# A change to a kernel

A Trainium2 kernel in raw Bass. Each change is traced through the code before it is run; then its result is given, and at the end why.

## The inputs

From the reference program:

~~~python
D_MODEL = 2048
BATCH = 1
SEQ = 512
DEPTH = 2
DEC_BATCH = 8
DEC_SEQ = 1
PAST_LEN = 4096
PAGE_SIZE = 128
HEAD_DIM = 128
H_HG = 4
H_ML = 6
H_RT = 6
W_HG = H_HG * HEAD_DIM
W_ML = H_ML * HEAD_DIM
W_RT = H_RT * HEAD_DIM
D_MIX = W_HG + W_ML + W_RT
CONV_W = 4
HG_CHUNK = 16
CHUNK = 64
ROPE_BASE = 10000.0
EPS = 1e-6
COL_SIZES = (W_HG, W_HG, W_HG,
             W_ML, W_ML, W_ML, H_ML, H_ML,
             W_RT, W_RT, W_RT,
             D_MIX)
N_IN = sum(COL_SIZES)
kernel_name = 'hymba_hgrn2_mlstm_retnet_step'
_drawn_inputs = setup_inputs
def setup_inputs(seed: int = 0) -> dict:
    key = jax.random.key(seed)
    ks = jax.random.split(key, 24)
    def nrm(k, shape, s):
        return s * jax.random.normal(k, shape, dtype=jnp.float32)
    return {
        'x_prompt': nrm(ks[0], (BATCH, SEQ, D_MODEL), 1.0),
        'x_sample': nrm(ks[1], (DEC_BATCH, DEC_SEQ, D_MODEL), 1.0),
        'state_hgrn': nrm(ks[2], (DEPTH, DEC_BATCH, H_HG, HEAD_DIM, HEAD_DIM), 0.5),
        'state_mlstm_C': nrm(ks[3], (DEPTH, DEC_BATCH, H_ML, HEAD_DIM, HEAD_DIM), 0.5),
        'state_mlstm_n': nrm(ks[4], (DEPTH, DEC_BATCH, H_ML, HEAD_DIM), 0.5),
        'state_mlstm_m': nrm(ks[5], (DEPTH, DEC_BATCH, H_ML), 1.0),
        'state_mlstm_conv': nrm(ks[6], (DEPTH, DEC_BATCH, CONV_W - 1, 2 * W_ML), 1.0),
        'state_ret': nrm(ks[7], (DEPTH, DEC_BATCH, H_RT, HEAD_DIM, HEAD_DIM), 0.5),
        'c_prompt': nrm(ks[8], (BATCH, D_MODEL), 1.0),
        'c_sample': nrm(ks[9], (DEC_BATCH, D_MODEL), 1.0),
        'g_norm': 1.0 + nrm(ks[10], (DEPTH, D_MODEL), 0.02),
        'w_ada': nrm(ks[11], (DEPTH, D_MODEL, 3 * D_MODEL), 0.5 * D_MODEL ** -0.5),
        'b_ada': nrm(ks[12], (DEPTH, 3 * D_MODEL), 0.02),
        'w_in': nrm(ks[13], (DEPTH, D_MODEL, N_IN), D_MODEL ** -0.5),
        'hgrn_lb': nrm(ks[14], (DEPTH, W_HG), 1.0),
        'mlstm_conv_w': nrm(ks[15], (DEPTH, CONV_W, 2 * W_ML), CONV_W ** -0.5),
        'mlstm_conv_b': nrm(ks[16], (DEPTH, 2 * W_ML), 0.02),
        'mlstm_b_i': nrm(ks[17], (DEPTH, H_ML), 0.1),
        'mlstm_b_f': jnp.linspace(3.0, 6.0, H_ML, dtype=jnp.float32)[None, :] + nrm(ks[18], (DEPTH, H_ML), 0.1),
        'mlstm_skip': 1.0 + nrm(ks[19], (DEPTH, W_ML), 0.02),
        'w_gn': 1.0 + nrm(ks[20], (DEPTH, D_MIX), 0.02),
        'w_out': nrm(ks[21], (DEPTH, D_MIX, D_MODEL), D_MIX ** -0.5),
        'g_final': 1.0 + nrm(ks[22], (D_MODEL,), 0.02),
    }
def setup_inputs(seed=0):
    import zlib
    import numpy as np
    out = dict(_drawn_inputs(seed))
    spreads = {}
    factors = {'mlstm_skip': 8.0, 'w_gn': 8.0, 'g_final': 2.826}
    for name, (base, spread) in spreads.items():
        noise = np.random.default_rng([zlib.crc32(name.encode()), seed]).standard_normal(out[name].shape)
        drawn = base * np.exp(spread * noise) if base else spread * noise
        out[name] = __import__('jax').numpy.asarray(drawn.astype(out[name].dtype))
    for name, factor in factors.items():
        out[name] = (out[name] * factor).astype(out[name].dtype)
    return out
~~~

## The kernel

This version passes the check below. Parts that the changes do not touch are left out, as marked.

~~~python
from contextlib import ExitStack
import numpy as np
import concourse.bass as bass
from concourse import mybir
F32 = mybir.dt.float32
F32R = mybir.dt.float32r
U8 = mybir.dt.uint8
ALU = mybir.AluOpType
ACT = mybir.ActivationFunctionType
P = 128
DEPTH, D, T, NS, HD = 2, 2048, 512, 8, 128
KB = D // P
TOK = T + NS
# ... lines 14 to 16 left out
NC = T // CH
# ... lines 18 to 57 left out
GR = 98
KINDS = ["rt"] + ["hg"] * H_HG + ["ml"] * H_ML + ["rt"] * (H_RT - 1)
FIRST_ML = KINDS.index("ml")
BASE = {"hg": 0, "ml": H_HG, "rt": H_HG + H_ML}
COUNT = {"hg": H_HG, "ml": H_ML, "rt": H_RT}
COLS = {"hg": COL_HG, "ml": COL_ML, "rt": COL_RT}
STORES = {"hg": 2, "ml": 9, "rt": 2}
# ... lines 65 to 68 left out
def constants():
# ... lines 70 to 80 left out
    pos = np.concatenate([np.arange(T, dtype=f), np.full(NS, PAST, f)])
# ... lines 82 to 91 left out
    for h in range(H_RT):
# ... lines 93 to 97 left out
        hc[h, :, HC_G:HC_G + NS] = np.exp(lg)
# ... lines 99 to 101 left out
def program(nc, x_prompt, x_sample, st_hg, st_c, st_n, st_m, st_conv, st_rt, c_prompt, c_sample, g_norm,
# ... lines 103 to 105 left out
    with ExitStack() as ctx:
# ... lines 107 to 111 left out
        mx = ctx.enter_context(nc.psum_tensor("mx", [P, 4, 512], F32))
# ... lines 113 to 133 left out
        z, zw = sb("z", P, TOK), sb("zw", P, TOK)
# ... lines 135 to 137 left out
        ho = k[:, 0:T].rearrange("p (c t) -> p c t", c=NC)
        st = sb("st", P, NC, HD + 1)
        ss2 = sb("ss", P, 2, NS, HD)
        apart = sb("apart", P, 3, 4 * 32)
        ct = sb("ct", P, HD)
        big = lev[:, 4:6, :].rearrange("p a b -> p (a b)")
# ... lines 144 to 149 left out
        cvr = sb("cvr", NS * PAD, 2, HD)
        cvc = sb("cvc", P, 2, NS * PAD)
        cvo = sb("cvo", PAD + NS, 2, HD)
# ... lines 153 to 155 left out
        sm = sb("sm", P, 64)
        bst = sb("bst", P, NC + 1, 6)
        bag = sb("bag", P, NC + 1, 2)
        rstd = sb("rstd", P, NC + 1)
# ... lines 160 to 177 left out
        gsb = sb("gsb", P, H_ML, NS)
        g8 = sb("g8", H_ML, 12, NS)
        g4 = sb("g4", H_ML, 4, NC)
        m6 = sb("m6", H_ML, NS)
# ... lines 182 to 188 left out
        pair = cst[0:GR, C_PAIR:C_PAIR + 2]
# ... lines 190 to 223 left out
        vs = {n: sem("v_" + n) for n in ("qk", "a", "chain", "ss", "ho", "blk", "lev", "pred",
                                         "conv_q", "conv_k", "ls", "lsz", "r", "qd", "osc", "nrow", "kw", "d1", "var")}
        as_ = {n: sem("a_" + n) for n in ("vt", "kt", "sr", "apart", "l1", "kk", "cvc",
                                          "cvo", "dt", "lg", "silu", "lgz", "z", "ct", "rs")}
# ... lines 228 to 235 left out
        crow, srow = rows_t[0:9, 2 * half_h:2 * half_h + D], rows_t[0:NS, 2 * half_h + D:2 * half_h + 2 * D]
# ... lines 237 to 247 left out
        def fin_rows(i):
            return slice(0, NS if FIN[i][0] == 4 else P)
# ... lines 250 to 254 left out
        def fold(m):
            if m == 0:
                return t3[:, 0:T]
            if m == LEVELS:
                return sm[:, 16:16 + NC]
# ... lines 260 to 291 left out
        def _(e):
# ... lines 293 to 344 left out
            for l in range(DEPTH):
# ... lines 346 to 354 left out
                state = {"hg": (st_hg, hg_s), "ml": (st_c, c_s), "rt": (st_rt, rt_s)}
                def fetch(h):
# ... lines 357 to 360 left out
                    if kind == "ml":
                        if n:
                            e.wait_ge(as_["cvc"], n)
# ... lines 364 to 366 left out
                        for s in range(2):
                            e.dma_start(nr2[s:GR:32, g % 2, :], st_n[l, s::2, i, :]).then_inc(nrow_in[g % 2], 16)
                    if kind == "rt":
                        e.dma_start(hc2[:, g % 2, :], hc_d[i]).then_inc(hc_in[g % 2], 16)
                def store(h):
# ... lines 372 to 377 left out
                    if kind == "ml":
                        e.wait_ge(as_["cvo"], n + 1)
                        for j in range(2):
                            cs = slice(i * HD + j * W_ML, (i + 1) * HD + j * W_ML)
                            e.dma_start(conv_p[l, 0, :, cs], cvo[0:PAD, j, :]).then_inc(stored, 16)
                            e.dma_start(conv_s[l, :, PAD - 1, cs], cvo[PAD:PAD + NS, j, :]).then_inc(stored, 16)
                    e.wait_ge(vs["ss"], g + 1)
                    e.dma_start(state[kind][1][l, :, i].rearrange("b k v -> k b v"), ss2[:, g % 2]).then_inc(stored, 16)
                    if kind == "ml":
                        e.wait_ge(vs["nrow"], n + 1)
                        for s in range(2):
                            e.dma_start(n_s[l, s::2, i, :], nr2[s:GR:32, g % 2, :]).then_inc(stored, 16)
                        e.dma_start(n_p[l, 0, i:i + 1].rearrange("h d -> d h"), st[:, NC - 1, HD:HD + 1],
                                    allow_slow_non_contiguous=True).then_inc(stored, 16)
                        e.wait_ge(as_["ct"], n + 1)
# ... lines 393 to 403 left out
                for h in range(NH):
# ... lines 405 to 407 left out
                    if kind == "ml":
# ... lines 409 to 543 left out
        def _(e):
# ... lines 545 to 565 left out
            for kb in range(KB):
                last = tr(mx[:, 3, kb * NS:(kb + 1) * NS], srow[:, kb * P:(kb + 1) * P], NS)
# ... lines 568 to 576 left out
            def norm(n):
                if n:
                    e.wait_ge(prm_taken, 4)
                for m, src in enumerate((zw, z)):
# ... lines 581 to 585 left out
            for l in range(DEPTH):
# ... lines 587 to 615 left out
                def block_columns(b):
# ... lines 617 to 619 left out
                    for c in range(2 if b else 4):
                        src = z[:, (2 * (b - 1) + c) * P:(2 * (b - 1) + c + 1) * P] if b else zw[:, c * P:(c + 1) * P]
# ... lines 622 to 715 left out
                    e.wait_ge(gsem["both"], l + 1)
# ... lines 717 to 720 left out
                def gate_columns():
# ... lines 722 to 730 left out
                    e.matmul(mx[:, 3, 64:64 + H_ML * NS], cst[0:H_ML, C_ONE:C_ONE + 128], g_diag[:, 64:64 + H_ML * NS],
                             start=True, stop=True).then_inc(gsem["tr"], 1)
                def hooks_of(h):
                        kind, i, n, g, t = head_of(l, h)
                        ss, hc = ss2[:, g % 2], hc2[:, g % 2]
                        def sample_rows():
                            e.wait_ge(vs["qk"], g + 1)
                            e.wait_ge(as_["apart"], g + 1)
                            for j, at in enumerate((1, 2, 0)):
                                last = tr(mx[0:GR, 3, j * HD:(j + 1) * HD], apart[:, at, 0:GR], P)
# ... lines 741 to 749 left out
                        def rows():
# ... lines 751 to 760 left out
                            if h + 1 < NH and KINDS[h + 1] == "ml":
                                e.wait_ge(hist_in, 32 * (l * H_ML + h + 2 - FIRST_ML))
                                for j in range(2):
                                    last = tr(mx[:, 3, 384 + 24 * j:384 + 24 * j + 24], cvr[:, j, :], NS * PAD)
                            last.then_inc(ps["tr"], 1)
                        def scores():
# ... lines 767 to 769 left out
                            if kind == "ml":
                                e.wait_ge(as_["cvo"], n + 1)
                                e.wait_ge(as_["dt"], n + 1)
# ... lines 773 to 777 left out
                        def level_scores(vs_range):
                            def run():
                                for lv in vs_range:
                                    if lv < 0:
                                        e.wait_ge(as_["kk"], n + 1)
# ... lines 783 to 798 left out
                        def states_u():
                            e.wait_ge(vs["a"], g + 1)
                            e.wait_ge(vs["blk"], g + 1)
                            e.wait_ge(as_["vt"], g + 1)
                            e.wait_ge(as_["kt"], g + 1)
                            e.wait_ge(as_["sr"], g + 1)
                            w = HD + 1 if kind == "ml" else HD
                            for c in range(NC):
                                last = e.matmul(mx[:, c, 0:w], kt[:, c, :], vt[:, c, 0:w], start=True, stop=True)
                            lhs = sw if kind == "ml" else sr[:, 1, :]
                            for j in range(4):
                                r = slice(32 * j, 32 * j + 2)
                                last = e.matmul(mx[:, j, 256:512], lhs[r, :], big[r, 0:256], start=True, stop=True)
                            last.then_inc(ps["u"], 1)
                        def outputs():
                            e.wait_ge(vs["ss"], g + 1)
                            w = HD + 1 if kind == "ml" else HD
# ... lines 816 to 820 left out
                            if kind == "ml":
# ... lines 822 to 831 left out
                        def ml_os():
                            e.wait_ge(vs["osc"], n + 1)
                            for j in range(4):
                                last = turn(mx[32 * j:32 * j + 2, 2, 0:HD], sm[:, 40 + 2 * j:42 + 2 * j], P)
                            last.then_inc(ps["ostr"], 1)
                            tr(mx[:, 3, 128:256], st[:, NC - 1, 0:HD], P).then_inc(ps["cback"], 1)
                        def back():
                            if kind == "ml":
                                e.wait_ge(as_["ct"], n + 1)
                            e.wait_ge(vs["ho"], g + 1)
                            for c in range(NC):
                                tr(mx[:, 2, c * CH:(c + 1) * CH], ho[:, c, :], P)
                            tr(mx[:, 3, 0:GR], hos[0:GR, :], GR).then_inc(ps["back"], 1)
                        def ml_conv():
                            e.wait_ge(taken, ht(g, 1))
                            for j, src in enumerate((x0, x1)):
                                last = tr(mx[0:PAD + NS, 2, j * HD:(j + 1) * HD], src[:, T:T + PAD + NS], P)
# ... lines 849 to 854 left out
                        if kind == "ml":
# ... lines 856 to 925 left out
            def turned(i):
# ... lines 927 to 930 left out
                n = NS if b == 4 else P
# ... lines 932 to 940 left out
            for b in range(4):
                e.matmul(mx[:, 3, b:b + 1], zw[:, b * P:(b + 1) * P], ones[:, 0:1], start=True, stop=True)
            e.matmul(mx[0:NS, 3, 4:5], zw[:, T:TOK], ones[:, 0:1], start=True, stop=True).then_inc(fin_sum, 1)
# ... lines 944 to 947 left out
        def _(e):
            def act(out, in_, func, **kw):
                return e.activation(out, in_, func, **kw)
# ... lines 951 to 957 left out
            act(c_log, c_log, ACT.Exp, scale=-1.0)
# ... lines 959 to 961 left out
            act(c_log, c_log, ACT.Exp).then_inc(silu_exp, 1)
            e.wait_ge(sct_ready, 2)
            act(o[:, :, T:TOK], mx[:, 3, 0:NS * KB].rearrange("p (k s) -> p k s", s=NS), ACT.Copy).then_inc(sct_taken, 1)
# ... lines 965 to 974 left out
            def norm(n):
# ... lines 976 to 979 left out
                act(t3[:], t3[:], ACT.Exp, scale=-0.5).then_inc(rs_made, 1)
# ... lines 981 to 983 left out
            def block_take(b):
                e.wait_ge(piece_used, KB + b * KB // 2)
                if b == 0:
                    act(zw[:, 0:T], mx[:, 0, :], ACT.Copy).then_inc(block_taken, 1)
# ... lines 988 to 994 left out
            for l in range(DEPTH):
# ... lines 996 to 1015 left out
                if l:
                    e.wait_ge(lb_diff, 1)
                    act(lbc[:, 2, :], lbc[:, 2, :], ACT.Exp, scale=-1.0)
# ... lines 1019 to 1021 left out
                    act(lbv[:], lbc[:, 0:2, :], ACT.Exp).then_inc(lb_exp, 1)
                def gate_logs():
# ... lines 1024 to 1028 left out
                    last.then_inc(gsem["both"], 1)
# ... lines 1030 to 1034 left out
                    act(g_log, g_log, ACT.Exp, scale=-1.0)
                    e.drain()
                    act(g_log, g_log, ACT.Ln, bias=1.0).then_inc(gsem["a1"], 1)
                def gate_exps():
                    e.wait_ge(gsem["v1"], l + 1)
                    act(iw6, iw6, ACT.Exp)
                    act(g_src[:, 0:T], g_src[:, 0:T], ACT.Exp)
                    act(g_floor[:, 0:T], g_floor[:, 0:T], ACT.Exp, scale=-1.0)
                    act(g4[:, 2, :], g4[:, 2, :], ACT.Exp)
                    act(g8[:, 0:2, :], g8[:, 4:6, :], ACT.Exp)
                    act(g8[:, 2, :], g8[:, 3, :], ACT.Exp, scale=-1.0).then_inc(gsem["a2"], 1)
                def head(h):
# ... lines 1047 to 1066 left out
                        def rows(scaled):
                            if g:
                                e.wait_ge(ps["tr"], g)
                            e.wait_ge(taken, ht(g, 2))
                            vqk = xv[:, 2 * (PAD + TOK):2 * (PAD + TOK) + 3 * TOK].rearrange("p (m t) -> p m t", m=3)[:, :, T:TOK]
                            if scaled == "hg":
                                act(by_four(apart[:, 1:2, :]), by_four(x1[:, PAD + T:PAD + TOK].unsqueeze(1)), ACT.Copy)
                                last = act(by_four(apart[:, 0:3:2, :]), by_four(vqk[:, 0:3:2, :]), ACT.Copy)
                            else:
                                e.wait_ge(vs["qk"], g + 1)
                                last = act(by_four(apart[:]), by_four(vqk), ACT.Copy)
                            last.then_inc(as_["apart"], 1)
                            e.wait_ge(ps["tr"], g + 1)
                            act(sr[0:GR], mx[0:GR, 3, 0:3 * HD].rearrange("p (j d) -> p j d", j=3), ACT.Copy).then_inc(as_["sr"], 1)
                            if h + 1 < NH and KINDS[h + 1] == "ml":
                                act(cvc[:], mx[:, 3, 384:432].rearrange("p (j r) -> p j r", j=2), ACT.Copy).then_inc(as_["cvc"], 1)
                            act(vt[:, :, 0:HD], mx[:, 1, :].rearrange("p (c d) -> p c d", c=NC), ACT.Copy).then_inc(as_["vt"], 1)
                            if scaled == "ml":
                                for c in range(NC):
                                    last = act(kt[:, c, :], mx[:, 2, c * HD:(c + 1) * HD], ACT.Copy, scale=gcol[:, i, 1, c:c + 1])
                            else:
                                last = act(kt, mx[:, 2, :].rearrange("p (c d) -> p c d", c=NC), ACT.Copy,
                                           scale=hc[:, HC_ST:HC_ST + 1] if scaled == "rt" else 1.0)
                            last.then_inc(as_["kt"], 1)
                        def log1p_exp(dst, src):
                            act(dst, src, ACT.Abs)
                            e.drain()
                            act(dst, dst, ACT.Exp, scale=-1.0)
                            e.drain()
                            return act(dst, dst, ACT.Ln, bias=1.0)
                        def silu(dst, src, name, count):
                            e.wait_ge(vs[name], n + 1)
                            log1p_exp(dst, src).then_inc(as_["lg"], 1)
                            e.wait_ge(vs["ls"], count)
                            act(dst, dst, ACT.Exp).then_inc(as_["silu"], 1)
                        if kind == "rt":
                            take(0, x0, PAD, swapped=t3)
                            take(1, x1, PAD, SCALE, swapped=t4)
                            take(2, v, 0)
                            e.wait_ge(hc_in[g % 2], 16 * same_parity(g))
                            rows("rt")
                        elif kind == "ml":
                            take(0, x0, PAD)
                            e.wait_ge(vs["r"], n + 1)
                            act(dt[:], dt[:], ACT.Exp).then_inc(as_["dt"], 1)
                            silu(t3[:], t1[:], "conv_q", 2 * n + 1)
                            take(1, x1, PAD)
                            e.wait_ge(ps["conv"], n + 1)
                            e.wait_ge(stored, 16 * stores_before(g))
                            act(cvo[:], mx[0:PAD + NS, 2, 0:2 * HD].rearrange("p (j d) -> p j d", j=2), ACT.Copy).then_inc(as_["cvo"], 1)
                            silu(t4[:], t2[:], "conv_k", 2 * n + 2)
                            take(2, v, 0)
                            rows("ml")
                        else:
                            take(0, x0, PAD)
                            f = x0[:, PAD:PAD + TOK]
                            e.drain()
                            log1p_exp(t1[:], f).then_inc(as_["l1"], 1)
                            e.wait_ge(vs["d1"], n + 1)
                            act(t3[:], t2[:], ACT.Exp)
                            if g:
                                e.wait_ge(ps["back"], g)
                            act(k[:], t4[:], ACT.Exp, bias=lbc[:, 1, i:i + 1]).then_inc(as_["kk"], 1)
                            if h == 1:
                                gate_logs()
                            if h == 3:
                                gate_exps()
                            take(1, x1, PAD, SCALE)
                            take(2, v, 0)
                            rows("hg")
                        e.wait_ge(head_done, g + 1)
                        if h + 1 == NH:
                            for kb in range(12):
                                e.wait_ge(z_quarter, 3 * l + kb // 4 + 1)
                                high_o(l, kb)
                        take(3, z, 0)
                        e.drain()
                        log1p_exp(zw[:], z[:]).then_inc(as_["lgz"], 1)
                        if h + 1 == NH:
                            for kb in range(12, KB - 1):
                                high_o(l, kb)
                        if kind == "ml":
# ... lines 1149 to 1160 stand in the diff
                high_o(l, KB - 1)
                for n in range(2, KB + 2):
                    if n < KB:
                        t = l * TILES + 4 * NH + n
                        high(t, t // 2 + 1, n % 2)
                    if l == 0:
                        if n == 11:
                            e.wait_ge(prm_tr, 2)
                            params(3)
                        for j in range(ADA_GROUPS - 1):
                            if (ada_quarter(4 * j + 3) + 6) // 4 == n - 1:
                                ada_take(j, (qd, dt), mx, 0)
            e.wait_ge(fin_ms, 1)
            for r, cs in ((slice(0, P), slice(0, 4)), (slice(0, NS), slice(4, 5))):
                act(sm[r, cs], sm[r, cs], ACT.Ln)
                e.drain()
                last = act(sm[r, cs], sm[r, cs], ACT.Exp, scale=-0.5)
                e.drain()
            last.then_inc(fin_rs, 1)
            for i in range(0, len(FIN), 2):
                b, r = FIN[i][0], fin_rows(i)
                e.wait_ge(fin_t, i + 1)
                act(fin_out(i), fin_bank(i)[r], ACT.Copy, scale=sm[r, b:b + 1]).then_inc(fin_act, 1)
        @block.vector
        def _(e):
            def tt(out, a_, b_, op):
                return e.tensor_tensor(out, a_, b_, op)
            def ts(out, a_, s1, s2, op0, op1=None):
                return e.tensor_scalar(out, a_, s1, s2, op0, op1) if op1 is not None else e.tensor_scalar(out, a_, s1, None, op0)
            def stt(out, a_, s, b_, op0, op1):
                return e.scalar_tensor_tensor(out=out, in0=a_, scalar=s, in1=b_, op0=op0, op1=op1)
            def bc(ap, axis, n):
                return ap.unsqueeze(axis).broadcast_to([*ap.shape[:axis], n, *ap.shape[axis:]])
            def absolute(out, a_):
                return stt(out, a_, -1.0, a_, ALU.mult, ALU.max)
            def chunk_sums(out, a_, r):
                for c in range(NC):
                    cs = slice(c * CH, (c + 1) * CH)
                    e.tensor_tensor_scan(out[:, cs], ones[r, :], a_[:, cs], 0.0, ALU.mult, ALU.add)
            M, A_, S_, MAX, MIN = ALU.mult, ALU.add, ALU.subtract, ALU.max, ALU.min
            e.memset(sct[:], 0.0)
            e.memset(g4[:], 0.0)
            e.memset(bag[:], 1.0)
            e.memset(apart[:], 0.0)
            e.memset(eps, EPS)
            e.memset(gs[:], 1.0)
            e.memset(nr2[:], 0.0)
            e.memset(mx[:], 0.0)
            e.drain().then_inc(init_done, 1)
            e.sem_inc(head_done, 1)
            e.wait_ge(silu_log, 1)
            c_cols, c_log = t1[:, 0:9 * KB], t2[:, 0:9 * KB]
            stt(c_log, c_cols, 0.0, c_log, MIN, S_)
            e.drain().then_inc(silu_sig, 1)
            e.wait_ge(silu_exp, 1)
            tt(sct[:, :, 0:9], c_cols.rearrange("p (k s) -> p k s", s=9), c_log.rearrange("p (k s) -> p k s", s=9), M)
            e.drain().then_inc(sct_made, 1)
            def square(n, add=True):
                tt(zw[:] if n == 0 else z[:], o[:, n, :], o[:, n, :], M)
                e.drain()
                if n and add:
                    tt(zw[:], zw[:], z[:], A_)
                    e.drain()
            e.wait_ge(sct_taken, 1)
            for kb in range(KB):
                e.wait_ge(xt_taken, kb + 1)
                square(kb, kb < KB - 1)
                if kb >= KB - 2:
                    e.sem_inc(sq_acc, 1)
            for l in range(DEPTH):
                bias2 = bc(bia[:, 0:3 * KB], 2, 9)
                prm2 = bc(prm[:, R_NORM:R_NORM + KB], 2, 9)
                if l == 0:
                    e.wait_ge(lm_in, 16)
                    ts(lmask[:], levf[:, 0:LEVELS * 128], 0.5, None, ALU.is_gt).then_inc(lm_taken, 1)
                    e.wait_ge(prm_taken, 2)
                    e.wait_ge(block_tr, 1)
                    tt(mod[:, 0:KB, :], mx[:, 2, :].rearrange("p (k x) -> p k x", x=32)[:, :, 0:9], bias2[:, 0:KB], A_)
                    e.wait_ge(rs_made, 1)
                else:
# ... lines 1241 to 1246 left out
                hs_all = t4[:, 0:KB * NS].rearrange("p (k s) -> p k s", s=NS)
# ... lines 1248 to 1251 left out
                else:
                    tt(hs_all, o[:, :, T:TOK], bc(t3[:, T:TOK], 1, KB), M)
# ... lines 1254 to 1256 left out
                for part in range(2):
# ... lines 1258 to 1268 left out
                    tt(hs, hs, bc(t3[:, T:TOK], 1, 8) if l else ag[:, ks, 1:9], M)
# ... lines 1270 to 1290 left out
                else:
                    tt(lbc[:, 2, :], lb0, lb1, S_)
                    tt(sm[:, 0:4], lb0, lb1, MAX)
                    e.drain()
                    absolute(lbc[:, 2, :], lbc[:, 2, :])
                    tt(sm[:, 4:8], lb1, sm[:, 0:4], S_)
                    tt(sm[:, 8:12], lb0, sm[:, 0:4], S_)
                    e.drain().then_inc(lb_diff, 1)
                    e.wait_ge(lb_ln, 1)
                    tt(lbc[:, 0, :], sm[:, 4:8], lbc[:, 2, :], S_)
                    tt(lbc[:, 1, :], sm[:, 8:12], lbc[:, 2, :], S_)
# ... lines 1302 to 1313 left out
                def gate_logarithms():
# ... lines 1315 to 1324 left out
                    tt(iw6.rearrange("p (c t) -> p c t", c=NC), r6.rearrange("p (c t) -> p c t", c=NC),
                       bc(g4[:, 0, :], 2, CH), A_)
                    tt(g_src[:, 0:T].rearrange("p (c t) -> p c t", c=NC), g_u[:, 0:T].rearrange("p (c t) -> p c t", c=NC),
                       bc(g4[:, 1, :], 2, CH), A_)
                    e.tensor_copy(g_floor[:, 0:T], g_m[:, 0:T])
                    e.drain().then_inc(gsem["v1"], 1)
                def gate_diagonals():
                    G = slice(0, H_ML)
                    e.wait_ge(gsem["a2"], l + 1)
                    tt(g_diag[:, 0:H_ML * NC].rearrange("p (h c) -> p h c", c=NC), bc(g4[:, 2, :], 1, H_ML),
                       bc(cst[G, C_ID:C_ID + H_ML], 2, NC), M)
                    tt(g_diag[:, 64:64 + H_ML * NS].rearrange("p (h c) -> p h c", c=NS), bc(g8[:, 0, :], 1, H_ML),
                       bc(cst[G, C_ID:C_ID + H_ML], 2, NS), M)
                    e.drain().then_inc(gsem["v2"], 1)
                def gate_copies():
# ... lines 1340 to 1347 left out
                    e.tensor_copy(gsb[:], mx[:, 3, 64:64 + H_ML * NS].rearrange("p (h s) -> p h s", s=NS))
# ... lines 1349 to 1361 left out
                for h in range(NH):
# ... lines 1363 to 1369 left out
                        def log_sigmoid(dst, src, name):
                            stt(dst, src, 0.0, dst, MIN, S_)
                            e.drain().then_inc(vs[name], 1)
                        def blocks(src, dst):
                            tt(dst.rearrange("p (s d) -> p s d", s=2), bc(src, 1, 2), bc(pair, 2, HD), M)
# ... lines 1375 to 1395 left out
                        if kind == "rt":
                            chunk_decay, token_decay = hc[:, HC_CD:HC_CD + NC], hc[:, HC_G:HC_G + NS]
# ... lines 1398 to 1405 left out
                            tt(a, mx[:, 0, :].rearrange("p (c t) -> p c t", c=NC), bc(hc[:, HC_D:HC_D + CH], 1, NC),
                               M)
                            e.drain().then_inc(vs["a"], 1)
                        elif kind == "ml":
                            chunk_decay, token_decay = gcol[:, i, 3, :], gsb[:, i, :]
                            e.wait_ge(rows_in, 32 * (n + 1))
                            tt(dt[:].rearrange("p (c t) -> p c t", c=NC), dt[:].rearrange("p (c t) -> p c t", c=NC),
                               bc(gcol[:, i, 0, :], 2, CH), A_)
                            e.drain()
                            tt(dt[:].rearrange("p (c t) -> p c t", c=NC), dt[:].rearrange("p (c t) -> p c t", c=NC),
                               bc(cst[:, C_NEG:C_NEG + 128], 1, NC), A_)
                            e.drain().then_inc(vs["r"], 1)
                            e.wait_ge(taken, ht(g, 0))
                            e.wait_ge(as_["cvc"], n + 1)
                            conv(0, t1, "conv_q")
                            e.wait_ge(as_["lg"], 2 * n + 1)
                            log_sigmoid(t3[:], t1[:], "ls")
                            e.wait_ge(as_["silu"], 2 * n + 1)
# ... lines 1424 to 1428 left out
                            e.wait_ge(as_["lg"], 2 * n + 2)
                            log_sigmoid(t4[:], t2[:], "ls")
                            e.wait_ge(as_["silu"], 2 * n + 2)
# ... lines 1432 to 1437 left out
                        else:
                            chunk_decay, token_decay = sm[:, 16:16 + NC], t3[:, T:TOK]
# ... lines 1440 to 1448 left out
                                w = paired(qd[:], m)
                                tt(w[:, :, 1, :], w[:, :, 1, :], folded(m, 0), M)
                            e.wait_ge(as_["l1"], n + 1)
                            f = x0[:, PAD:PAD + TOK]
                            stt(t2[:], f, 0.0, t1[:], MIN, S_)
                            e.drain()
                            tt(t4[:], t2[:], f, S_)
                            e.drain().then_inc(vs["d1"], 1)
                            e.wait_ge(as_["kk"], n + 1)
                            ts(t3[:], t3[:], lbv[:, 1, i:i + 1], lbv[:, 0, i:i + 1], M, A_)
                            e.drain()
                            for m in range(1, LEVELS + 1):
                                tt(fold(m), fold(m - 1)[:, 0::2], fold(m - 1)[:, 1::2], M)
                                if m <= 4:
                                    k_step(m)
                                e.drain()
                            e.memset(a[64:128, :, 0:64], 0.0)
                            if h == FIRST_ML - 1:
                                gate_copies()
                            e.wait_ge(taken, ht(g, 1))
                            tt(qd[:], x1[:, PAD:PAD + T], t3[:, 0:T], M)
                            e.drain().then_inc(vs["lev"], 1)
                            e.sem_inc(vs["qk"], 1)
                            for lv in range(LEVELS):
                                e.wait_ge(ps["score"], scorec(l, h, lv + 2))
                                q_step(lv + 1)
                                e.drain().then_inc(vs["lev"] if lv + 1 < LEVELS else vs["kw"], 1)
                                for x in (-1, 0) if lv == 0 else (lv,):
                                    bank = mx[:, (x + 1) % 4, 0:256].rearrange("p (c t) -> p c t", c=NC)
                                    for b in range(1 if x + 1 == LEVELS else 2):
                                        r = slice(64 * b, 64 * b + 64)
                                        if x < 0:
                                            tt(a[r, :, r], bank[r], bc(ident[r, r], 1, NC), M)
                                        elif x + 1 == LEVELS:
                                            e.tensor_copy(a[0:64, :, 64:128], bank[r])
                                        else:
                                            mk = lmask[r, 128 * x + 64 * b:128 * x + 64 * b + 64]
                                            e.copy_predicated(a[r, :, r], bc(mk, 1, NC), bank[r])
                                    e.drain().then_inc(vs["pred"], 1)
                                if 1 <= lv <= 3:
                                    k_step(lv + 4)
                                    e.drain()
                            e.sem_inc(vs["a"], 1)
                        if h == 3:
                            gate_diagonals()
                        e.wait_ge(state_in[g % 2], (g // 2 + 1) * 16)
                        tt(ss, ss, bc(token_decay, 2, HD), M)
                        e.wait_ge(as_["sr"], g + 1)
                        if kind == "ml":
                            ts(sw[0:GR], sr[0:GR, 1, :], gs[0:GR, i, 1:2], None, M)
                            e.drain()
                            e.wait_ge(nrow_in[g % 2], 32 * same_parity(g))
                            stt(nr[0:GR], nr[0:GR], gs[0:GR, i, 0:1], sw[0:GR], M, A_)
                            e.drain().then_inc(vs["nrow"], 1)
                            e.tensor_tensor_reduce(out=t3[0:GR, 0:HD], in0=nr[0:GR], in1=sr[0:GR, 0, :], scale=1.0, scalar=0.0,
                                                   op0=M, op1=A_, accum_out=sm[0:GR, 63:64])
                            ts(sw[0:GR], sr[0:GR, 2, :], gs[0:GR, i, 1:2], None, M)
                            e.memset(vt[:, :, HD:HD + 1], 1.0)
                            blocks(sr[0:GR, 1, :], big[0:GR, 0:256])
                            blocks(sr[0:GR, 0, :], q_pairs[0:GR, :])
                        else:
                            blocks(sr[0:GR, 2, :], big[0:GR, 0:256])
                        e.drain().then_inc(vs["blk"], 1)
                        if h + 1 == NH:
                            for kb in range(LOW_FIRST):
                                e.wait_ge(o_hi, l * KB + kb + 1)
                                tt(hl[:, kb, :], o[:, kb, :], hh[:, kb, :].bitcast(F32), S_).then_inc(o_lo_first, 1)
                        e.wait_ge(ps["u"], g + 1)
                        e.wait_ge(stored, 16 * stores_before(g))
                        w = HD + 1 if kind == "ml" else HD
                        for c in range(NC):
                            uc = mx[:, c, 0:w]
                            if c == 0:
                                e.tensor_copy(st[:, 0, 0:w], uc)
                            else:
                                stt(st[:, c, 0:w], st[:, c - 1, 0:w], chunk_decay[:, c:c + 1], uc, M, A_)
                            e.drain()
                        e.drain().then_inc(vs["chain"], 1)
                        ss4 = ss.rearrange("p (j s) v -> p j (s v)", s=2)
                        tt(ss4, ss4, mx[:, 0:4, 256:512], A_)
# ... lines 1529 to 1555 stand in the diff
                            e.drain()
# ... lines 1557 to 1566 stand in the diff
                            r = slice(0, P if c < NC else GR)
                            e.bn_stats(bst[r, c, :], ho[:, c, :] if c < NC else hos[0:GR])
                        e.drain()
                        for c in range(NC + 1):
                            r = slice(0, P if c < NC else GR)
                            e.bn_aggr(bag[r, c, :], bst[r, c, :])
                        e.drain()
                        for r, cs in ((slice(0, P), slice(0, NC)), (slice(0, GR), slice(NC, NC + 1))):
                            mean, var = bag[r, cs, 0], bag[r, cs, 1]
                            if kind == "hg":
                                tt(mean, mean, mean, M)
                                e.drain()
                                tt(var, var, mean, A_)
# ... lines 1580 to 1585 stand in the diff
                            hc_ = ho[:, c, :] if c < NC else hos[0:GR]
                            if kind == "hg":
                                ts(hc_, hc_, rstd[r, c:c + 1], None, M)
                            else:
                                ts(hc_, hc_, bag[r, c, 0:1], rstd[r, c:c + 1], S_, M)
                        e.drain().then_inc(vs["ho"], 1)
                        e.wait_ge(as_["z"], g + 1)
                        tt(z[:], z[:], zw[:], M)
                        e.drain()
                        e.wait_ge(ps["back"], g + 1)
                        if h == 0:
                            e.wait_ge(y_saved, (l + 1) * 16)
                        dst = o[:, BASE[kind] + i, :]
                        def by_pair(ap):
                            return ap.rearrange("p (j s) -> p j s", s=2)
                        ho_s = mx[:, 3, 0:P].rearrange("p (j x) -> p j x", x=32)[:, :, 0:2]
                        if kind == "ml":
                            e.wait_ge(as_["ct"], n + 1)
                            ts(t2[:], q[:], prm[:, R_SKIP + i:R_SKIP + i + 1], None, M)
                            e.drain()
                            stt(t2[:, 0:T], mx[:, 2, :], gain, t2[:, 0:T], M, A_)
                            stt(by_pair(t2[:, T:TOK]), ho_s, gain, by_pair(t2[:, T:TOK]), M, A_)
                            e.drain()
                            tt(dst, t2[:], z[:], M)
                        else:
                            stt(dst[:, 0:T], mx[:, 2, :], gain, z[:, 0:T], M, M)
                            stt(by_pair(dst[:, T:TOK]), ho_s, gain, by_pair(z[:, T:TOK]), M, M)
                        e.drain().then_inc(head_done, 1)
                e.wait_ge(gate_tr, l + 1)
                tt(mod[:, 2 * KB:3 * KB, :], mx[:, 0, :].rearrange("p (k x) -> p k x", x=32)[:, :, 0:9],
                   bc(bia[:, 2 * KB:3 * KB], 2, 9), A_)
                e.drain().then_inc(gate_ready, 1)
                for n in range(KB):
                    if n < 2:
                        e.wait_ge(y_first[n], (l + 1) * 16)
                    else:
                        e.wait_ge(y_in[n % 4], (l * (KB // 4 - (n % 4 < 2)) + (n + 2) // 4) * 16)
                    e.wait_ge(tile_done, l * TILES + 4 * NH + n + 1)
                    gt, yt = mod[:, 2 * KB + n, :], y_tile(n)
                    p0, p1 = pj[:, 2 * (n % 2), 0:HALF], pj[:, 2 * (n % 2) + 1, 0:HALF]
                    stt(o[:, n, 0:HALF], p0, gt[:, 0:1], yt[:, 0:HALF], M, A_)
                    stt(o[:, n, HALF:T], p1[:, 0:T - HALF], gt[:, 0:1], yt[:, HALF:T], M, A_)
                    tt(sm[:, 0:NS], p1[:, T - HALF:HALF], gt[:, 1:9], M)
                    e.drain()
                    tt(o[:, n, T:TOK], yt[:, T:TOK], sm[:, 0:NS], A_)
                    e.drain().then_inc(out_added, 1)
                    square(n, l or n < KB - 1)
                    if l < DEPTH - 1:
                        if n >= KB - 2:
                            e.sem_inc(sq_acc, 1)
                    else:
                        if n == KB - 1:
                            e.sem_inc(fin_acc, 1)
                        ts(o[:, n, :], o[:, n, :], bia[:, 3 * KB + n:3 * KB + n + 1], None, M)
                        e.drain().then_inc(fin_n, 1)
            e.wait_ge(fin_sum, 1)
            for r, cs in ((slice(0, P), slice(0, 4)), (slice(0, NS), slice(4, 5))):
                ts(sm[r, cs], mx[r, 3, cs], 1.0 / D, EPS, M, A_)
            e.drain().then_inc(fin_ms, 1)
            e.wait_ge(fin_rs, 1)
            for i in range(1, len(FIN), 2):
                b, r = FIN[i][0], fin_rows(i)
                e.wait_ge(fin_t, i + 1)
                ts(fin_out(i), fin_bank(i)[r], sm[r, b:b + 1], None, M).then_inc(fin_dve, 1)
_IN = ["x_prompt", "x_sample", "state_hgrn", "state_mlstm_C", "state_mlstm_n", "state_mlstm_m", "state_mlstm_conv",
       "state_ret", "c_prompt", "c_sample", "g_norm", "w_ada", "b_ada", "w_in", "hgrn_lb", "mlstm_conv_w",
       "mlstm_conv_b", "mlstm_b_i", "mlstm_b_f", "mlstm_skip", "w_gn", "w_out", "g_final"]
def _states(b):
    return [(DEPTH, b, H_HG, HD, HD), (DEPTH, b, H_ML, HD, HD), (DEPTH, b, H_ML, HD), (DEPTH, b, H_ML),
            (DEPTH, b, PAD, 2 * W_ML), (DEPTH, b, H_RT, HD, HD)]
_OUT = [(1, T, D), (NS, 1, D)] + _states(1) + _states(NS)
def kernel(**inputs):
    import concourse.bacc as bacc
    from concourse.bass_utils import run_bass_kernel_spmd as run
    nc = bacc.Bacc("TRN2", target_bir_lowering=False, num_devices=1, dynamic_dma_scratch_size=1024)
    arrays, args = {}, []
    given = [(n, np.ascontiguousarray(inputs[n])) for n in _IN] + list(zip(("cst", "hc", "rope", "lm"), constants()))
    for name, arr in given:
        arrays["in_" + name] = arr
        args.append(nc.dram_tensor("in_" + name, arr.shape, mybir.dt.from_np(arr.dtype), kind="ExternalInput").ap())
    for i, shape in enumerate(_OUT):
# ... lines 1667 to 1670 left out
~~~

## The check

Each version is built for the chip and then run in the instruction-level simulator with its race detector on. The run must end, and the outputs must be finite and agree with the reference within bounds. A version can fail by a data race, a semaphore race, a deadlock, NaN or inf, wrong values, a read of memory that it has not written, or a refusal by the build. The simulator fills memory that was never written with NaN and refuses most reads of bytes that still belong to an earlier tile.

## Change 1, to the kernel above

~~~diff
--- before.py
+++ after.py
@@ -1149,12 +1149,12 @@
                             e.wait_ge(ps["cback"], n + 1)
                             e.wait_ge(stored, 16 * stores_before(g))
                             act(ct[:], mx[:, 3, 128:256], ACT.Copy).then_inc(as_["ct"], 1)
-                        e.wait_ge(vs["lsz"], g + 1)
-                        act(zw[:], zw[:], ACT.Exp).then_inc(as_["z"], 1)
                         e.wait_ge(vs["var"], g + 1)
                         act(rstd[:], bag[:, :, 1], ACT.Ln)
                         e.drain()
                         act(rstd[:], rstd[:], ACT.Exp, scale=-0.5).then_inc(as_["rs"], 1)
+                        e.wait_ge(vs["lsz"], g + 1)
+                        act(zw[:], zw[:], ACT.Exp).then_inc(as_["z"], 1)
                 for h in range(NH):
                     head(h)
                 e.wait_ge(head_done, (l + 1) * NH + 1)
@@ -1529,27 +1529,19 @@
                         e.drain().then_inc(vs["ss"], 1)
                         e.wait_ge(ps["o"], g + 1)
                         if kind == "ml":
+                            tt(big.rearrange("p (j n) -> p j n", j=4), ss4, mx[:, 0:4, 256:512], M)
                             den = sm[:, 34:38]
                             e.tensor_copy(den, mx[:, 0:NC, HD])
                             e.drain()
+                            e.reduce_sum(sm[:, 40:48], big.rearrange("p (s d) -> p s d", s=NS), axis=mybir.AxisListType.X)
                             absolute(den, den)
-                            e.drain()
+                            e.drain().then_inc(vs["osc"], 1)
                             tt(den, den, gcol[:, i, 2, :], MAX)
                             e.drain()
                             e.reciprocal(den, den)
+                            absolute(sm[0:GR, 63:64], sm[0:GR, 63:64])
                             e.drain()
                             tt(ho, mx[:, 0:NC, 0:HD], bc(den, 2, HD), M)
-                        else:
-                            e.tensor_copy(ho, mx[:, 0:NC, 0:HD])
-                        e.drain()
-                        if kind == "ml":
-                            tt(big.rearrange("p (j n) -> p j n", j=4), ss4, mx[:, 0:4, 256:512], M)
-                            e.drain()
-                            e.reduce_sum(sm[:, 40:48], big.rearrange("p (s d) -> p s d", s=NS), axis=mybir.AxisListType.X)
-                            absolute(sm[0:GR, 63:64], sm[0:GR, 63:64])
-                            e.drain().then_inc(vs["osc"], 1)
-                            e.wait_ge(as_["lgz"], g + 1)
-                            log_sigmoid(zw[:], z[:], "lsz")
                             tt(sm[0:GR, 63:64], sm[0:GR, 63:64], gs[0:GR, i, 2:3], MAX)
                             e.drain()
                             e.reciprocal(sm[0:GR, 63:64], sm[0:GR, 63:64])
@@ -1557,10 +1549,10 @@
                             e.wait_ge(ps["ostr"], n + 1)
                             ts(hos[0:GR], mx[0:GR, 2, 0:HD], sm[0:GR, 63:64], None, M)
                         else:
+                            e.tensor_copy(ho, mx[:, 0:NC, 0:HD])
                             tt(big[0:GR, 0:256].rearrange("p (s d) -> p s d", s=2),
                                mx[0:GR, 3, 256:512].rearrange("p (s d) -> p s d", s=2), bc(pair, 2, HD), M)
-                            e.wait_ge(as_["lgz"], g + 1)
-                            log_sigmoid(zw[:], z[:], "lsz")
+                            e.drain()
                             tt(hos[0:GR], big[0:GR, 0:HD], big[0:GR, HD:2 * HD], A_)
                         e.drain()
                         for c in range(NC + 1):
@@ -1580,6 +1572,8 @@
                                 e.drain()
                             ts(var, var, EPS, None, A_)
                         e.drain().then_inc(vs["var"], 1)
+                        e.wait_ge(as_["lgz"], g + 1)
+                        log_sigmoid(zw[:], z[:], "lsz")
                         e.wait_ge(as_["rs"], g + 1)
                         for c in range(NC + 1):
                             r = slice(0, P if c < NC else GR)
~~~

### Trace

1. Hunks.
- Scalar: the wait on vs["lsz"] and the Exp of zw (incrementing as_["z"]) move behind the rstd block (vs["var"], as_["rs"]).
- Vector, "ml" branch: the big product moves first; reduce_sum into sm[:, 40:48] and the vs["osc"] increment move up; the absolute of sm[0:GR, 63:64] moves; `tt(ho, mx[:, 0:NC, 0:HD], ...)` now follows the increment; the as_["lgz"] wait and log_sigmoid leave. Touched: big, mx banks 0 to 3, sm 34:38, 40:48, 63.
- Vector, else branch: the ho copy moves here; the wait and log_sigmoid are replaced by a plain drain.
- Vector: the as_["lgz"] wait and log_sigmoid(zw, z, "lsz") land between the vs["var"] increment and the as_["rs"] wait.

2. Do the moved lsz/z/var/rs lines form a cycle? For g = 0, Scalar increments lgz to 1, waits var >= 1, increments rs to 1, waits lsz >= 1, increments z to 1. Vector increments var to 1, waits lgz >= 1 (posted before Scalar's var wait), increments lsz to 1, waits rs >= 1, later waits z >= 1. Scalar's rs needs only var; its z needs lsz, which needs only lgz. Each semaphore still rises once per head, so g = 7 uses 8 and the last head g = 31 (2 layers of 16) uses 32. For "ml", Scalar waits ps["cback"] first, which needs vs["osc"], and Vector posts that earlier than var. The chain is acyclic.

3. Is zw still ordered? Scalar writes zw in log1p_exp and increments lgz; Vector's stt in log_sigmoid rewrites it after `e.wait_ge(as_["lgz"], g + 1)`, then drains and increments lsz; Scalar's Exp waits lsz; `tt(z[:], z[:], zw[:], M)` waits as_["z"]. Every hand-over has its wait.

4. Same-engine read-after-write in the "ml" branch. big is written by the first tt, and `e.drain()` stands before reduce_sum. ss4 was written before the drain that posts vs["ss"]. den: copy, drain, absolute, drain, MAX, drain, reciprocal, drain, then the read in the ho product. sm column 63: absolute, drain, MAX, drain, reciprocal, drain (line 1556), then the scalar read. In the else branch big is written, drained by the new `e.drain()`, then read into hos; ho is drained before bn_stats. All of these close on explicit drains.

5. What does vs["osc"] release? ml_os on TensorE: `e.wait_ge(vs["osc"], n + 1)`, then four `turn(mx[32 * j:32 * j + 2, 2, 0:HD], ...)`, writing bank 2, columns 0:128, at partitions 0:2, 32:34, 64:66, 96:98, then `tr(mx[:, 3, 128:256], ...)` into bank 3. No other wait is printed in ml_os; the body of turn is left out.

6. Which Vector reads of mx sit before and after the increment? NC = 4 (states_u writes mx[:, c] for c in range(NC), and sm[:, 34:38] is four wide). Before the drain carrying vs["osc"]: mx[:, 0:4, 256:512] and mx[:, 0:NC, HD]. After it, ahead of the wait on `ps["ostr"]`: `tt(ho, mx[:, 0:NC, 0:HD], bc(den, 2, HD), M)`, which reads banks 0 to 3, columns 0:128, all 128 partitions. In the old order that read was followed by two drains before the increment, so TensorE could overwrite bank 2 only after it.

7. Run for the first "ml" head: KINDS is one "rt", four "hg", then "ml", so h = 5, n = 0. Vector raises osc to 1. TensorE passes its wait and writes mx[0:2, 2, 0:128] and the three other pairs. Vector meanwhile runs MAX, reciprocal, absolute and then the ho product, which reads mx[0:2, 2, 0:128] as chunk 2 of the outputs. Does any line order the two? Between the increment and the ho product Vector has only drains, which order its own instructions. `e.wait_ge(ps["ostr"], n + 1)` comes after the read. TensorE waits for nothing that Vector posts after the read until vs["ho"] in back(). The same bytes are thus written by TensorE and read by VectorE unordered. The Trainium skill, "PSUM — Partial Sum Buffer", states that two engines on one bank and quadrant at once raise a collision even at different columns, so the bank 3 transpose at 128:256 conflicts with the read of mx[:, 3, 0:128] too. The pattern repeats for n = 1 through n = 11.

8. Remaining place: the else branch reads banks 0 to 3 after ps["o"], and back() overwrites banks 2 and 3 only after vs["ho"], posted behind a drain that follows both reads. Heads 0 to 4 therefore run clean.

9. Weighing: the semaphore reordering and same-engine dependencies hold. The missing order between ml_os's writes to bank 2 and the ho product's read exists on every schedule from h = 5 of layer 0. Wrong ho rows would appear only at the output comparison, so the race detector is expected to report the PSUM race first.

Verdict before the run: it fails with a data race (chance of passing: 3 in 100).

### Result

The version failed with a data race.

~~~text
PsumBankConflict: PSUM bank conflict (core 0): PE WRITE(mx) and the earlier DVE READ(mx) both use PSUM bank 6, partitions 0-31, and nothing orders them: the earlier instruction is DVE instruction #541 and engine PE is only synchronized with DVE instructions through #537.
Prior Instruction I-25629 : DVE TensorTensor out=[dt.float32@xv_set+2086:[[2606, 128], [1, 512]]] in=[dt.float32@mx_set:[[2048, 128], [512, 4], [1, 128]], dt.float32@sm_set+34:[[64, 128], [1, 4], [0, 128]]] op=AluOpType.mult 
Current Instruction I-5908 :  PE Matmult wait:S[v_osc]>=1 out=[dt.float32@mx_set+1024:[[2048, 2], [1, 128]]] in=[dt.float32@cst_set:[[395, 128], [1, 128]], dt.float32@sm_set+40:[[64, 128], [1, 2]]] start_tensor_calc=True stop_tensor_calc=True tile_size=(128, 32) tile_position=(0, 0) 
~~~

## Why change 1 failed

Another version passed the same check. Against the failing version:

~~~diff
--- before.py
+++ after.py
@@ -1529,21 +1529,21 @@
                         e.drain().then_inc(vs["ss"], 1)
                         e.wait_ge(ps["o"], g + 1)
                         if kind == "ml":
+                            den, den2 = sm[:, 34:38], sm[:, 20:24]
                             tt(big.rearrange("p (j n) -> p j n", j=4), ss4, mx[:, 0:4, 256:512], M)
-                            den = sm[:, 34:38]
+                            e.tensor_copy(ho, mx[:, 0:NC, 0:HD])
                             e.tensor_copy(den, mx[:, 0:NC, HD])
                             e.drain()
                             e.reduce_sum(sm[:, 40:48], big.rearrange("p (s d) -> p s d", s=NS), axis=mybir.AxisListType.X)
                             absolute(den, den)
                             e.drain().then_inc(vs["osc"], 1)
                             tt(den, den, gcol[:, i, 2, :], MAX)
+                            absolute(sm[0:GR, 63:64], sm[0:GR, 63:64])
                             e.drain()
                             e.reciprocal(den, den)
-                            absolute(sm[0:GR, 63:64], sm[0:GR, 63:64])
-                            e.drain()
-                            tt(ho, mx[:, 0:NC, 0:HD], bc(den, 2, HD), M)
                             tt(sm[0:GR, 63:64], sm[0:GR, 63:64], gs[0:GR, i, 2:3], MAX)
                             e.drain()
+                            tt(den2, den, den, M)
                             e.reciprocal(sm[0:GR, 63:64], sm[0:GR, 63:64])
                             e.drain()
                             e.wait_ge(ps["ostr"], n + 1)
@@ -1563,6 +1563,9 @@
                             r = slice(0, P if c < NC else GR)
                             e.bn_aggr(bag[r, c, :], bst[r, c, :])
                         e.drain()
+                        if kind == "ml":
+                            tt(bag[:, 0:NC, 1], bag[:, 0:NC, 1], den2, M)
+                            e.drain()
                         for r, cs in ((slice(0, P), slice(0, NC)), (slice(0, GR), slice(NC, NC + 1))):
                             mean, var = bag[r, cs, 0], bag[r, cs, 1]
                             if kind == "hg":
@@ -1575,6 +1578,9 @@
                         e.wait_ge(as_["lgz"], g + 1)
                         log_sigmoid(zw[:], z[:], "lsz")
                         e.wait_ge(as_["rs"], g + 1)
+                        if kind == "ml":
+                            tt(rstd[:, 0:NC], rstd[:, 0:NC], den, M)
+                            e.drain()
                         for c in range(NC + 1):
                             r = slice(0, P if c < NC else GR)
                             hc_ = ho[:, c, :] if c < NC else hos[0:GR]
~~~

The increment of `vs["osc"]` moved ahead of the VectorE read of `mx[:, 0:NC, 0:HD]`. `ml_os` waits on `e.wait_ge(vs["osc"], n + 1)` and then `turn(mx[32 * j:32 * j + 2, 2, 0:HD], ...)` writes there. After the increment VectorE still runs `tt(ho, mx[:, 0:NC, 0:HD], bc(den, 2, HD), M)`. The message names this pair: I-25629 reads mx with `[512, 4], [1, 128]` and `sm_set+34` (den); I-5908 waits `S[v_osc]>=1` and writes `mx_set+1024` = 2 × 512, mx index 2, on two partitions. PE is synchronized only through #537; the read is #541. In the earlier passing kernel that read stood before the drain carrying `vs["osc"]`.

The rule comes from the message and from the Trainium skill, "PSUM — Partial Sum Buffer": two engines must not use one bank and quadrant unordered.

The repair moves the read up as `e.tensor_copy(ho, mx[:, 0:NC, 0:HD])`, ahead of two drains, the second incrementing `vs["osc"]`, and drops the late product, keeping `den2` for later scaling. That read now completes before TensorE is released, and the later read into `hos` still waits on `ps["ostr"]`, which cures the race.

A chip could be harmed too (not run): by that page, where the two accesses overlap in time, a collision raises an error and readers mostly get wrong data, and the write can replace chunk 2's values before they are read.

The trace in hindsight. The forecast was right. Step 7 decided it, with step 6: it named the write to `mx[0:2, 2, 0:128]` released by osc = 1 against the ho product, the pair in the message. The trace's bank numbers are indices of mx: its bank 2 is PSUM bank 6 in the message.

Step 5 rested on the left-out body of `turn`; the message settles it as a PE matmul whose printed wait is `v_osc`. Step 2's 16 heads per layer follows from KINDS (1 + 4 + 6 + 5). The second conflict in step 7, the transpose into `mx[:, 3, 128:256]` against the same read, is not reported (the message prints one conflict only); the passing version removes it by the same move.

To carry over. When a semaphore increment that releases TensorE writes into PSUM is moved earlier, list every read of those banks and quadrants that now follows the increment on the signalling engine; each must complete before it or be covered by another wait.
